# A change to a kernel

A Trainium2 kernel in raw Bass for eight cores. Each change is traced through the code before it is run; then its result is given, and at the end why.

## The inputs

From the reference program:

~~~python
D_MODEL = 1024
BATCH = 1
SEQ = 512
DEPTH = 2
GRID_W = 64
CTX_LEN = 256
N_MIXERS = 4
MIX_CONV = 0
MIX_POOL = 1
MIX_MLA = 2
MIX_CHUNK = 3
BRANCH = D_MODEL
EPS = 1e-6
CONV_WIDTH = 31
POOL_WINDOWS = (2, 4, 8, 16)
POOL_GROUP = BRANCH // len(POOL_WINDOWS)
MLA_HEADS = D_MODEL // 128
MLA_NOPE = 128
MLA_ROPE = 64
MLA_V = 128
MLA_Q_RANK = 3 * D_MODEL // 8
MLA_KV_RANK = D_MODEL // 4
MLA_KVC = MLA_KV_RANK + MLA_ROPE
MLA_SCALE = (MLA_NOPE + MLA_ROPE) ** -0.5
ROPE_THETA = 10000.0
Q_BLOCK = 128
CHUNK = 128
CHUNK_GROUPS = 8
CHUNK_GC = BRANCH // CHUNK_GROUPS
DEPTH_2 = 1
SB_HEADS = 16
SB_HEAD_DIM = 64
SB_WIDTH = SB_HEADS * SB_HEAD_DIM
RET_HEADS = 4
RET_QK_DIM = 256
RET_V_DIM = 2 * RET_QK_DIM
RET_QK_WIDTH = RET_HEADS * RET_QK_DIM
RET_V_WIDTH = RET_HEADS * RET_V_DIM
N_BRANCH = 2
BLOCK = 128
D_FF = -(-8 * D_MODEL // (3 * 256)) * 256
ROPE_BASE = 10000.0
N_MOD = 6
IN_WIDTH = 3 * SB_WIDTH + 2 * RET_QK_WIDTH + 2 * RET_V_WIDTH + N_BRANCH * D_MODEL
def setup_inputs(seed=0):
    out = dict(first_inputs(seed))
    for name, value in second_inputs(seed + 1).items():
        if name != "x":
            out[name + "_2"] = value
    return out
def setup_inputs(seed=0):
    import zlib
    import numpy as np
    out = dict(_drawn_inputs(seed))
    spreads = {}
    factors = {'norm_g': 3.2,
     'b_mod': 5.792,
     'cv_db': 8.0,
     'cv_ln_g': 7.122,
     'cv_ln_b': 8.0,
     'pl_scale': 5.311,
     'g_norm1_2': 13.561,
     'b_branch_2': 62.926,
     'g_norm2_2': 13.07,
     'g_final_2': 8.145}
    for name, (base, spread) in spreads.items():
        noise = np.random.default_rng([zlib.crc32(name.encode()), seed]).standard_normal(out[name].shape)
        drawn = base * np.exp(spread * noise) if base else spread * noise
        out[name] = jnp.asarray(drawn.astype(out[name].dtype))
    for name, factor in factors.items():
        out[name] = (out[name] * factor).astype(out[name].dtype)
    return out
~~~

## The kernel

This version passes the check below. Parts that the changes do not touch are left out, as marked.

~~~python
from contextlib import ExitStack
import numpy as np
import concourse.bass as bass
from concourse import mybir
P = 128
N_CORES = 8
D = 1024
T = 512
OWN = T // N_CORES
KB = D // P
TB = T // P
TILE_W = 256
# ... lines 13 to 25 left out
GROUPS = 4
# ... lines 27 to 35 left out
N_SB = N_POOL_OUT + 4
WIDE = ("sk", "sv", "rk")
STEPS = ("own_h", "late", "late_sum", "late_turn", "pick_h", "split", "scores", "after", "attend", "gain2", "rope", "gates", "ret_scores", "turn_h", "mix_h", "drain", "head_squares",
         "head_norm", "norm2", "final")
def plan():
    items = [("pick_h",), ("sk", 0), ("own_h",), ("sv", 0), ("late_sum", 3), ("sq", 0), ("late_turn", 8), ("split", 2), ("sq", 1), ("br", 0), ("scores", 0), ("late", 2)]
    fill = [("br", 1), ("br", 2), ("br", 3), ("rg", 0), ("rg", 1), ("rg", 2)]
    for g in range(GROUPS - 1):
        items += [("split", 2 * g + 3), ("late", 2), ("sk", g + 1), ("late", 2), ("after", g), fill[2 * g], ("attend", g)]
        items += [("split", 2 * g + 4), ("late", 2), ("sv", g + 1), fill[2 * g + 1], ("late_sum", 4 + g), ("scores", g + 1), ("late_turn", 9 + g)]
        items += [("late", 2)] if g < 2 else []
    items += [("rope",), ("gain2",), ("split", 9), ("rk", 0), ("after", 3), ("rq", 0), ("attend", 3), ("gates", "br")]
    items += [("split", 10), ("rk", 1), ("psb", 0), ("rq", 1), ("rg", 3), ("ret_scores", 0), ("split", 11), ("rk", 2), ("psb", 1)]
    items += [("rk", 3), ("ret_scores", 1), ("ret_scores", 2), ("turn_h", 0), ("ret_scores", 3)] + [("turn_h", q) for q in range(1, 4)]
    items += [("mix_h", q) for q in range(4)]
    items += [("rv", 0), ("gates", "rg"), ("rv", 1), ("head_squares", 0), ("rv", 2), ("head_squares", 1), ("head_norm", 0),
              ("rv", 3), ("head_squares", 2), ("head_norm", 1), ("drain",), ("head_squares", 3), ("head_norm", 2),
              ("pret", 0, 0), ("head_norm", 3), ("pret", 1, 0), ("pret", 0, 1), ("pret", 1, 1), ("drain",)]
    items += [("out", 0), ("out", 1), ("drain",), ("norm2",)]
    items += [("ff", j) for j in range(FFB // 2)]
    items += [("ffo", u, i) for u in range(2) for i in range(3)] + [("drain",), ("final",)]
    return items
PLAN = plan()
TILES = [(item, part) for item in PLAN if item[0] not in STEPS for part in range(1 if item[0] in WIDE else 2)]
N_TILES = N_SB + len(TILES)
TILE_NO = {item: N_SB + i for i, (item, part) in enumerate(TILES) if part == 0}
WIDE_NO = {item: w for w, item in enumerate(i for i in PLAN if i[0] in WIDE)}
WIDE_TILE = [TILE_NO[item] for item in WIDE_NO]
PARTS = {"pret": 2, "ffo": 3}
def unit_of(item):
    return item[:2] if item[0] in PARTS else item
def is_first(item):
    return item[0] not in PARTS or item[2] == 0
def is_last(item):
    return item[0] not in PARTS or item[2] == PARTS[item[0]] - 1
UNIT_NO = {}
for _item in PLAN:
    if _item[0] not in WIDE and _item[0] not in STEPS and is_last(_item):
        UNIT_NO[unit_of(_item)] = len(UNIT_NO)
N_BANKS = 4
UNIT_BANK, UNIT_BEFORE, _in_bank = {}, {}, {}
for _item in PLAN:
    _u = unit_of(_item)
    if _item[0] not in WIDE and _item[0] not in STEPS and is_first(_item):
        _order = sorted(range(N_BANKS if UNIT_NO[_u] >= UNIT_NO[("rv", 0)] else 2), key=lambda i: _in_bank.get(i, -1))
        if _item[0] == "sq":
            _order = [2 + _item[1]]
        UNIT_BANK[_u], UNIT_BEFORE[_u] = _order[0], _in_bank.get(_order[0])
        _in_bank[_order[0]] = UNIT_NO[_u]
OWN_KB = KB // 2
def own_blocks(item, part):
    kb = FFB - 2 * KB if item[0] == "ffo" and is_last(item) else KB
    return min(OWN_KB, kb - OWN_KB * part)
def tile_floats(n):
    if n < N_SB or TILES[n - N_SB][0][0] in WIDE:
        return KB * TILE_W
    return own_blocks(*TILES[n - N_SB]) * 2 * TILE_W
RAW_SLOTS = 17
# ... lines 94 to 104 stand in the diff
def chunk_tile(chunk):
    return 2 + (chunk - N_FIRST) // 4
def raw_slot(n):
    return RAW_SLOT[n]
DMA_LOW = tuple(range(N_CONV + 3, N_CONV + 12))
RAW_USE, RAW_BEFORE = [], []
_uses = {}
for _n in range(N_TILES):
    _slot = raw_slot(_n)
    RAW_BEFORE.append(_uses[_slot][-1] if _slot in _uses else None)
    _uses.setdefault(_slot, []).append(_n)
    RAW_USE.append(len(_uses[_slot]))
MOD_G = 512
N_MOD_GROUPS = 12 * D // MOD_G
MOD_CHUNKS = 4
N_CHUNKS = MOD_CHUNKS * N_MOD_GROUPS
FIRST_GROUPS = 4
N_FIRST = MOD_CHUNKS * FIRST_GROUPS
FIRST_RING = 8
CHUNK_RING = 3
EARLY_RING = 5
MOD_SETS = ((0, 1), (1, 1), (2, 1), (3, 1), (4, 2), (6, 4), (10, 2), (12, 4), (16, 2), (18, 2), (20, 2), (22, 2))
MAX_SET = 4
M_CONV_GATE, M_POOL_NORM, M_POOL_GATE, M_MIX_NORM = (i + 1 for i in range(4, 8))
LATE_GROUP = 10
N_EARLY = MOD_CHUNKS * LATE_GROUP
N_LATE = N_CHUNKS - N_EARLY
def reads_of(g):
    return MOD_CHUNKS * g if g <= LATE_GROUP else N_EARLY + (g - LATE_GROUP) // 2
def set_of(g):
    return max(i for i, (first, _) in enumerate(MOD_SETS) if first <= g)
PAD_C = 31
PAD_W = 2 * PAD_C + 1
COLS = {}
_at = 0
for _name, _n in (("norm_g", 16), ("b_mod", 48), ("b_ada", 48), ("cv_db", 8), ("cv_ln_g", 8),
                  ("cv_ln_b", 8), ("pl_scale", 8), ("g_norm1", 8), ("g_norm2", 8), ("g_final", 8),
                  ("b_branch", 16), ("c", 8), ("c_2", 8), ("dw", 8 * CONV_W)):
    COLS[_name] = _at
    _at += _n
N_COLS = _at
C_MEAN, C_EYE, C_NTRI, C_NONE, C_POOL = (P * i for i in range(5))
C_SEL = C_POOL + 4 * 16
N_CONST = C_SEL + 2 * MAX_SET
O_SEL = 0
O_MASK = O_SEL + N_CORES
O_ROPE = O_MASK + TB * OWN
N_OWN_CONST = O_ROPE + 2 * OWN
def build_program(nc, w_stream, mod_stream, x_in, cols_in, const_in, rope_in, own_in, decay_in, out):
    with ExitStack() as ctx:
# ... lines 155 to 160 left out
        def sem(name):
            return ctx.enter_context(nc.semaphore(name))
        K = 1024
# ... lines 164 to 234 left out
        sbk = blocks(place("sbk", v1, 2 * T, F32), T)
# ... lines 236 to 244 left out
        rk = [blocks(place(f"rk_{i}", v1 + 4 * K * i, 2 * T, F32), T) for i in range(2)]
# ... lines 246 to 259 left out
        ps = ctx.enter_context(nc.psum_tensor("ps", [P, 2, 2, T], F32))
        at_ps = ctx.enter_context(nc.psum_tensor("at_ps", [P, 4, T], F32))
        ps_tok = ps[:, :, :, :].rearrange("p s m (h c) -> p s (m h) c", c=TILE_W)
        own_ps = [ps[:, s, m, 0:TILE_W] for s in (1, 0) for m in range(2)]
# ... lines 264 to 268 left out
        hk_banks = [[at_ps[:, r, :] for r in range(2)] if q == 2 else [ps[:, 0, r, :] for r in range(2)] for q in range(4)]
# ... lines 270 to 307 left out
        kv_first, kv_second, sbq_done = sem("kv_first_half"), sem("kv_second_half"), sem("sbq_done")
        z_done, stick_step, stick_ln = sem("z_done"), sem("stick_step"), sem("stick_ln")
        sp_split, after_done, a_exp = sem("sp_split"), sem("after_done"), sem("a_exp")
# ... lines 311 to 350 left out
            return first_chunk[c % FIRST_RING // 4][:, c % 4]
        def set_ps(n):
            return at_ps[:, 3, TILE_W:TILE_W + 4 * n].rearrange("p (s h i) -> p s h i", s=2, h=2)
        def set_cols(t, first, n):
            if first < FIRST_GROUPS:
                return t[:, 0:16].rearrange("p (h k) -> p k h", h=2)[:, 2 * first:2 * first + 2, :].unsqueeze(3)
            return t[:, 4 * first:4 * (first + n)].rearrange("p (i h s) -> p s h i", h=2, s=2)
        def out_bank(n):
            return 1 - n % 2 if n >= N_POOL_OUT else n % 2
        GRP_OUT = [ps[:, 0, m, :] for m in range(2)] + [at_ps[:, i, :] for i in range(4)] + [ps[:, 1, m, :] for m in range(2)]
        HALF = (slice(0, TILE_W), slice(TILE_W, T))
        def last_out(n, h):
            return [ps[:, out_bank(n), m, 0:TILE_W] if h == 0 else at_ps[:, 1 + m, 0:TILE_W] for m in range(2)]
        def last_stat(n, h):
            return at_ps[:, 0, 0:TILE_W] if h == 0 else ps[:, out_bank(n), 0, TILE_W:T]
        def raw_free(engine, n):
            if n < N_SB:
                split_done(engine, n)
            elif n in WIDE_TILE:
                split_done(engine, N_SB + WIDE_TILE.index(n))
            else:
                engine.wait_ge(tile_done, n + 1)
        slot_opens = {2: (h_lo_ready, 8 * 4), 3: (h_lo_ready, 8 * 5), 4: (h_lo_ready, 8 * 5), 5: (x_picked, N_CORES), 6: (x_picked, N_CORES)}
        slot_opens |= {i: (tile_done, TILE_NO[("rk", 2 + i % 2)] + 1) for i in range(7, 11)}
        slot_opens |= {i: (hk_turned, KB) for i in range(11, 15)}
        slot_opens |= {15: (s_decayed, RET_HEADS), 16: (mix_done, KB // 2)}
        block = ctx.enter_context(nc.Block())
        @block.sync
        def _(sp):
            sp.dma_start(cols[:, :], cols_in).then_inc(cols_in_s, 16)
            sp.dma_start(x_sb[:, 0:2, :], x_in[:, 0:2, :]).then_inc(x_in_s[0], 16)
            sp.dma_start(c_stage[:, :], const_in).then_inc(const_in_s, 16)
            for i in range(1, 4):
                sp.dma_start(x_sb[:, 2 * i:2 * i + 2, :], x_in[:, 2 * i:2 * i + 2, :]).then_inc(x_in_s[i], 16)
            def first_half(n):
                sp.dma_start(raw_at[n][:, 0:1024], w_stream[n, :, 0:1024]).then_inc(first_w_in[n], 16)
            def second_half(n):
                sp.dma_start(raw_at[n][:, 1024:2048], w_stream[n, :, 1024:2048]).then_inc(w_landed[n], 16)
            first_half(0)
            for c in range(N_FIRST):
                if c == 2 * MOD_CHUNKS:
                    first_half(1)
                if c == 3 * MOD_CHUNKS:
                    second_half(0)
                    second_half(1)
                if c >= FIRST_RING:
                    sp.wait_ge(mod_read, c - FIRST_RING + 1)
                sp.dma_start(first_slot(c), mod_stream[c // MOD_CHUNKS, c % MOD_CHUNKS]).then_inc(first_in[c % FIRST_RING], 16)
# ... lines 399 to 405 stand in the diff
                sp.dma_start(raw_at[slot][:, 0:floats], w_stream[n, :, 0:floats]).then_inc(w_landed[slot], 16)
            def load_chunk(c):
                slot = (c - N_FIRST) % EARLY_RING
                if c >= N_FIRST + EARLY_RING:
                    sp.wait_ge(mod_read, c - EARLY_RING + 1)
                else:
                    sp.wait_ge(mods_ready, FIRST_GROUPS)
                sp.dma_start(early_chunk[slot], mod_stream[c // MOD_CHUNKS, c % MOD_CHUNKS]).then_inc(chunk_in[slot], 16)
            load(2)
            load(3)
            for c in range(N_FIRST, N_FIRST + EARLY_RING):
                load_chunk(c)
            for n in range(4, N_TILES):
                load(n)
                for c in range(N_FIRST, N_EARLY - EARLY_RING):
                    if chunk_tile(c) == n - 2:
                        load_chunk(c + EARLY_RING)
        @block.gpsimd
        def _(pool):
            nc.gpsimd.memset(csil[:, :, :], 0.0).then_inc(csil_zeroed, 1)
            nc.gpsimd.memset(one_col[:, :], 0.0).then_inc(one_col_done, 1)
            pool.wait_ge(one_col_done, 1)
            nc.gpsimd.memset(one_col[:, PAD_C:PAD_C + 1], 1.0).then_inc(one_col_done, 1)
            for i, n in enumerate(DMA_LOW):
                pool.wait_ge(w_negated, i + 1)
                pool.dma_start(w_lo[:, n % 2].bitcast(F32), w_raw[:, n % 2], accum_op=ALU.add).then_inc(lo_added[n % 2], 16)
            for c in range(N_EARLY, N_CHUNKS):
                slot = (c - N_FIRST) % CHUNK_RING
                if c >= N_EARLY + CHUNK_RING:
                    pool.wait_ge(late_step, c - CHUNK_RING - N_EARLY + 1)
                else:
                    pool.wait_ge(mod_read, N_EARLY)
                pool.dma_start(mod_chunk[:, slot], mod_stream[c // MOD_CHUNKS, c % MOD_CHUNKS]).then_inc(late_in[slot], 16)
        @block.tensor
        def _(pe):
            def three(out_ap, a_hi, a_lo, b_hi, b_lo, start, stop, inc=None):
                nc.tensor.matmul(out_ap, a_hi, b_hi, start=start, stop=False, skip_group_check=True)
                nc.tensor.matmul(out_ap, a_hi, b_lo, start=False, stop=False, skip_group_check=True)
                last = nc.tensor.matmul(out_ap, a_lo, b_hi, start=False, stop=stop, skip_group_check=True)
                if inc is not None:
                    last.then_inc(inc, 1)
            def split_ready(n):
                high_done(pe, n)
                split_done(pe, n)
            def tile(n, slot, src_hi, src_lo, before_block=None, ks=range(KB), first=True, last=True, finish=True,
                     quarter=None, half_done=None, every=4):
                bank = out_bank(n)
                if n != 2:
                    split_ready(n)
                if before_block is None:
# ... lines 456 to 458 left out
                for i, (m, k) in enumerate(steps):
                    if before_block is not None and m == 0:
                        before_block(k)
                    if quarter is not None and i and i % every == 0:
# ... lines 463 to 465 left out
                    three(ps[:, bank, m, :], w_hi[:, slot, k, c], w_lo[:, slot, k, c], src_hi[:, k, :], src_lo[:, k, :],
                          first and k == ks[0], last and k == ks[-1], inc)
                if quarter is not None:
                    quarter(True)
            def tile_lows_last(n, quarter, src_hi=h_hi, src_lo=h_lo):
                bank, slot = out_bank(n), n % 2
                high_done(pe, n)
                steps = [(m, k) for m in range(2) for k in range(KB)]
                for i, (m, k) in enumerate(steps):
# ... lines 475 to 477 left out
                    for part in (src_hi, src_lo):
                        nc.tensor.matmul(ps[:, bank, m, :], w_hi[:, slot, k, c], part[:, k, :], start=k == 0 and part is src_hi, stop=False,
                                         skip_group_check=True)
                split_done(pe, n)
                for i, (m, k) in enumerate(steps):
# ... lines 483 to 485 left out
                    last = nc.tensor.matmul(ps[:, bank, m, :], w_lo[:, slot, k, c], src_hi[:, k, :], start=False, stop=k == KB - 1,
# ... lines 487 to 514 left out
            def tile_by_halves(u, n, slot, between, m_done, amid=None):
                for h in range(2):
                    if h and amid is not None:
                        amid()
                    for k in range(KB):
                        pe.wait_ge(*((h_lo_ready, 8 * FILL[u] + k + 1) if h else (lo_half, 8 * (u - 2) + k + 1)))
                        for m in range(2):
                            c = slice(P * m, P * m + P)
                            three(ps[:, 0, m, HALF[h]], w_hi[:, slot, k, c], w_lo[:, slot, k, c], h_hi[:, k, HALF[h]], h_lo[:, k, HALF[h]],
# ... lines 524 to 533 left out
            def mod_step(c):
# ... lines 535 to 540 left out
                else:
                    slot, use = (c - N_FIRST) % EARLY_RING, (c - N_FIRST) // EARLY_RING
                    chunk = early_chunk[slot]
                    pe.wait_ge(chunk_in[slot], 16 * use + 16)
# ... lines 545 to 585 left out
            def late_quarters(n, quarter=None):
                count = [0]
                def step(last=False):
                    if quarter is not None:
# ... lines 590 to 623 left out
            def first_block(n, k):
# ... lines 625 to 630 left out
                for m in range(2):
                    c = slice(P * m, P * m + P)
                    three(ps[:, n, m, :], w_hi[:, n, k, c], w_lo[:, n, k, c], h_hi[:, k, :], h_lo[:, k, :], k == 0, k == KB - 1,
# ... lines 634 to 692 left out
            def square_all(last=False):
                if not squared:
                    for k in range(KB):
                        norm_stat(1, k)
                    squared.append(True)
# ... lines 698 to 731 left out
            def own_item(item, src, src0, ready):
                bank, before = UNIT_BANK[unit_of(item)], UNIT_BEFORE[unit_of(item)]
                if item[0] == "sq" and item[1] == 0:
                    pe.wait_ge(kv_first, 1)
                    pe.wait_ge(kv_second, 1)
                elif item == ("br", 0):
                    pe.wait_ge(kv_first, 2)
                    pe.wait_ge(kv_second, 2)
                if is_first(item) and before is not None:
                    pe.wait_ge(y_copied, before + 1)
                for part in range(2):
                    n = TILE_NO[item] + part
                    pe.wait_ge(w_landed[raw_slot(n)], 16 * RAW_USE[n])
                    blocks_here = own_blocks(item, part)
                    for kk in range(blocks_here):
                        k = OWN_KB * part + kk
                        if ready is not None:
# ... lines 749 to 759 left out
            def first_value_highs():
                high_done(pe, N_SB + 1)
                pe.wait_ge(root_ready, 4)
                for tb in range(2):
                    c = slice(P * tb, P * tb + P)
                    for k in range(KB):
                        for part in (h_hi, h_lo):
                            nc.tensor.matmul(ps_tok[:, 1, tb, :], part[:, k, c], w_hi[:, 0, k, :],
                                             start=tb == 0 and k == 0 and part is h_hi, stop=False, skip_group_check=True)
# ... lines 769 to 781 left out
            def wide_tile(item, between):
                kind, i, w = item[0], item[1], WIDE_NO[item]
                split_ready(N_SB + w)
                if kind == "rk" and i:
                    pe.wait_ge(rot_read, i)
                elif w > 1:
                    pe.wait_ge(kv_first, w)
                    pe.wait_ge(kv_second, w)
# ... lines 790 to 793 left out
                if item == ("sv", 0):
                    first_value_rest(between)
                    return
                if item == ("sk", 1):
                    pe.wait_ge(y_copied, UNIT_NO[("sq", 1)] + 1)
                for m, k in [(m, k) for m in range(2) for k in range(KB)]:
                    inc = (tile_done if m else block_done) if k == KB - 1 else None
                    if kind == "sv":
                        continue
                    c = slice(P * m, P * m + P)
                    three(ps[:, 0, m, :], hi[:, k, c], lo[:, k, c], h_hi[:, k, :], h_lo[:, k, :], k == 0, k == KB - 1, inc)
                    if m == 0 and k == KB - 1:
                        between()
                if kind == "sv":
# ... lines 808 to 815 left out
            def scores(g):
                pe.wait_ge(kv_first, 2 * g + 1)
                pe.wait_ge(kv_second, 2 * g + 1)
# ... lines 819 to 821 left out
                for j in range(TB):
                    c = slice(P * j, P * j + P)
                    for p in range(2):
                        nc.tensor.matmul(z_ps[:, j, P * p:P * p + P], sbk[:, p, c], sbq[:, 2 * g + p, :],
# ... lines 826 to 829 left out
            def subtract_after(g):
# ... lines 831 to 836 left out
                last.then_inc(after_done, 1)
            def attend(g):
                pe.wait_ge(a_exp, g + 1)
                pe.wait_ge(kv_first, 2 * g + 2)
                pe.wait_ge(kv_second, 2 * g + 2)
# ... lines 842 to 849 left out
            def ret_scores(h):
                pe.wait_ge(rk_done, 2 * h + 2)
                pe.wait_ge(rq_done, 2 * (h // 2) + 2)
                if h == 0:
                    pe.wait_ge(a_exp, GROUPS)
                elif h >= 2:
                    pe.wait_ge(s_decayed, h - 1)
                for j in range(TB):
                    for c in range(2):
                        k = slice(P * j, P * j + P)
                        last = nc.tensor.matmul(at_ps[:, h % 2, OWN * j:OWN * j + OWN], rk[h % 2][:, c, k], rq[:, h, c, :],
                                                start=j == 0 and c == 0, stop=j == TB - 1 and c == 1, skip_group_check=True)
                last.then_inc(s_done, 1)
            def turn_h(q):
# ... lines 864 to 871 left out
                for r in range(2):
                    bank = hk_banks[q][r]
                    for i in range(4):
                        tb, c = 2 * r + i // 2, i % 2
                        for part in (h_hi, h_lo):
                            last = nc.tensor.matmul(bank[:, P * i:P * i + P], part[:, 2 * q + c, P * tb:P * tb + P], eye_r[:, :],
                                                    start=i == 0 and part is h_hi, stop=i == 3 and part is h_lo, skip_group_check=True)
                    last.then_inc(hk_turned, 1)
            def mix_h(q):
                pe.wait_ge(hk_first, q + 1)
                pe.wait_ge(hk_second, q + 1)
                if q == 0:
                    pe.wait_ge(s_decayed, RET_HEADS)
                    pe.wait_ge(o_copied, 2 * GROUPS)
# ... lines 886 to 915 left out
            def own_source(kind, item):
                if kind in ("sq", "br", "rq", "rg"):
                    return h_own, 0, (h_own_ready, 1)
                if kind == "psb":
                    return osb, 0, (o_copied, 2 * GROUPS)
# ... lines 921 to 930 left out
            def flush():
                if pending is not None:
                    turn(pending)
            for item in PLAN:
# ... lines 935 to 938 left out
                elif kind not in STEPS:
                    src, src0, ready = own_source(kind, item)
                    if ready is not None:
# ... lines 942 to 970 left out
        def _(act):
            def split(n, slot):
                act.wait_ge(w_landed[slot], (n - slot) * 8 + 16)
                if n in DMA_LOW:
                    nc.scalar.activation(w_lo[:, slot], w_raw[:, slot], ACT.Copy, scale=-1.0).then_inc(w_negated, 1)
                nc.scalar.activation(w_hi[:, slot], w_raw[:, slot], ACT.Copy).then_inc(w_hi_done, 1)
            def done(n):
                act.wait_ge(tile_done, n + 1)
            def squares(u, k, src, dst=None, inc=sq_ready):
# ... lines 980 to 985 left out
                nc.scalar.activation(sq[:, k % SQ_RING, :] if dst is None else dst, src, ACT.Square).then_inc(inc, 1)
# ... lines 987 to 994 left out
            def norm_hi(u, n_free, ks=range(KB)):
                r, part = SHIFT[u]
                idx = NORM_NO[u]
                if n_free:
                    done(n_free - 1)
# ... lines 1000 to 1004 left out
            def update_steps(n0, u):
                for j in range(3):
                    done(n0 + j)
# ... lines 1008 to 1013 left out
            def norm_by_halves(n, u):
# ... lines 1015 to 1041 left out
                done(n)
# ... lines 1043 to 1045 left out
            def copy_set(i):
# ... lines 1047 to 1049 left out
                nc.scalar.activation(mod_copy[:, :], at_ps[:, 3, 0:TILE_W], ACT.Copy).then_inc(mod_copied, 1)
            def take_set(i):
                first, n = MOD_SETS[i]
                act.wait_ge(mod_summed, i + 1)
                nc.scalar.activation(set_cols(mods, first, n), set_ps(n), ACT.Copy).then_inc(mods_ready, 1)
# ... lines 1055 to 1064 left out
            def first_hi(n):
                act.wait_ge(first_w_in[n], 16)
                nc.scalar.activation(w_hi[:, n, 0:4], w_raw[:, n, 0:4], ACT.Copy).then_inc(first_w_hi, 1)
            def second_hi(n):
                act.wait_ge(w_landed[n], 16)
                nc.scalar.activation(w_hi[:, n, 4:8], w_raw[:, n, 4:8], ACT.Copy).then_inc(w_hi_done, 1)
# ... lines 1071 to 1084 left out
            for j in range(4):
                n = N_CONV + 2 * j
                done(n)
                if j:
                    act.wait_ge(y_ready, 2 * j)
                else:
                    act.wait_ge(w_landed[0], 32)
                    nc.scalar.activation(w_hi[:, 0, 0:4], w_raw[:, 0, 0:4], ACT.Copy).then_inc(first_w_hi, 1)
                    act.wait_ge(h_lo_ready, 8)
                nc.scalar.activation(sa[:, 0:2, :], ps[:, n % 2], ACT.Copy).then_inc(a_copied, 1)
                if j:
                    split(n + 2, n % 2)
                else:
                    nc.scalar.activation(w_hi[:, 0, 4:8], w_raw[:, 0, 4:8], ACT.Copy).then_inc(w_hi_done, 1)
                done(n + 1)
                nc.scalar.activation(sa[:, 2:4, :], ps[:, (n + 1) % 2], ACT.Sigmoid).then_inc(sig_ready, 1)
# ... lines 1101 to 1108 left out
                for m in range(2):
                    for i in range(PE_TAPS[j]):
                        c = COLS["dw"] + CONV_W * (2 * j + m) + CONV_W - PE_TAPS[j] + i
                        last = nc.scalar.activation(diag[:, diag_at[j % 2] + PE_TAPS[j] * m + i, :],
                                                    eye_r[:, :].bitcast(F32), ACT.Copy, scale=cols[:, c:c + 1])
# ... lines 1114 to 1118 left out
            def gate(j):
                n = N_CONV + 8 + j
                done(n)
                nc.scalar.activation(gs_sb[:, 2 * j:2 * j + 2, :], ps[:, n % 2], ACT.Silu).then_inc(gs_ready, 1)
# ... lines 1123 to 1134 left out
            for k in range(KB):
                if k + 1 < KB:
                    ln_activate(k + 1)
                act.wait_ge(ln_y, k + 1)
                nc.scalar.activation(g_hi[:, k, :], y_sb[:, k, :], ACT.Copy).then_inc(h_hi_ready, 1)
                if k == 3:
                    gate(3)
            update_steps(N_CONV_OUT, 2)
            act.wait_ge(pads_done, 2)
            for j in range(4):
                n = N_POOL + j
                done(n)
                if j:
                    act.wait_ge(g_lo_ready, 2 * j)
                nc.scalar.activation(vpad[:, :, POOL_PAD:POOL_PAD + T], ps[:, n % 2], ACT.Copy).then_inc(v_copied, 1)
                split(n + 2, n % 2)
                for m in range(2):
                    act.wait_ge(pooled, 2 * j + m + 1)
                    nc.scalar.activation(g_hi[:, 2 * j + m, :], pool_b[:, m, 0:T], ACT.Copy).then_inc(g_hi_ready, 1)
                if j == 0:
                    copy_set(6)
                elif j == 2:
                    take_set(6)
            for j in range(4):
                n = N_POOL + 4 + j
                done(n)
                if j == 3:
                    copy_set(7)
                nc.scalar.activation(gs_sb[:, 2 * j:2 * j + 2, :], ps[:, n % 2], ACT.Silu).then_inc(gs_ready, 1)
                split(n + 2, n % 2)
                if j == 3:
                    take_set(7)
            for k in range(KB):
                act.wait_ge(grp_y, k + 1)
                nc.scalar.activation(h_hi[:, k, :], sa[:, k % 4, :], ACT.Copy).then_inc(h_hi_ready, 1)
            done(N_GRP)
            split(N_GRP + 2, N_GRP % 2)
            update_steps(N_POOL_OUT, 3)
            def wide_split(w):
                n = WIDE_TILE[w]
                done(WIDE_TILE[w - 2])
                act.wait_ge(w_landed[raw_slot(n)], 16 * RAW_USE[n])
                nc.scalar.activation(w_hi[:, (w + 1) % 2], raw_wide[raw_slot(n)], ACT.Copy).then_inc(w_hi_done, 1)
            def wide_first(item):
                kind, i, w = item[0], item[1], WIDE_NO[item]
                if kind == "rk":
                    return
                act.wait_ge(block_done, w + 1)
                if i:
# ... lines 1184 to 1189 stand in the diff
                u = UNIT_NO[unit_of(item)]
                if u >= 2:
                    act.wait_ge(y_turned, u - 1)
                nc.scalar.activation(y_copy[:, u % 2, :], own_ps[UNIT_BANK[unit_of(item)]], ACT.Copy).then_inc(y_copied, 1)
            def own_rest(item):
                kind, i, u = item[0], item[1], UNIT_NO[unit_of(item)]
                if kind == "ff":
                    act.wait_ge(y_turned, u + 1)
                    if i:
                        act.wait_ge(y_taken, u)
                    nc.scalar.activation(f_silu[:, :, :], turn_ps.rearrange("p (c s) t -> p c s t", s=2)[:, :, 0, :],
                                         ACT.Silu).then_inc(f_silu_done, 1)
                elif kind in ("out", "ffo"):
                    act.wait_ge(x_new, (0 if kind == "out" else 2) + i + 1)
                    nc.scalar.activation(t_own[:, 4 * i:4 * i + 4, :], x_own[:, 4 * i:4 * i + 4, :], ACT.Square).then_inc(xo_sq, 1)
                    if kind == "ffo" and i == 0:
                        log_table()
            def softplus_log(g):
                act.wait_ge(z_done, g + 1)
                if g:
                    act.wait_ge(o_done, g)
                nc.scalar.activation(z_tmp[:, :], z_flat, ACT.Abs).then_inc(stick_step, 1)
                act.wait_ge(stick_step, 2 * g + 1)
                nc.scalar.activation(z_tmp[:, :], z_tmp[:, :], ACT.Exp, scale=-1.0).then_inc(stick_step, 1)
                act.wait_ge(stick_step, 2 * g + 2)
                nc.scalar.activation(z_tmp[:, :], z_tmp[:, :], ACT.Ln, bias=1.0).then_inc(stick_ln, 1)
            def attended(g):
                act.wait_ge(o_done, g + 1)
                for half in range(2):
                    r = slice(64 * half, 64 * half + 64)
                    nc.scalar.activation(osb[r, 2 * g:2 * g + 2, :], o_ps[r, :, r], ACT.Copy).then_inc(o_copied, 1)
            def inverse_own(src, dst, scale, stat, count, root, rs_sem):
                act.wait_ge(stat, count)
                nc.scalar.activation(dst, src, ACT.Ln, scale=scale, bias=eps_c[:, 0:1]).then_inc(root, 1)
                act.wait_ge(root, count)
                nc.scalar.activation(dst, dst, ACT.Exp, scale=-0.5).then_inc(rs_sem, 1)
            pending = later = None
            for item in PLAN:
                kind = item[0]
                if kind in WIDE:
                    if pending is not None:
                        own_rest(pending)
                    wide_first(item)
                    pending = None
                    if later is not None:
                        attended(later)
                        later = None
                elif kind not in STEPS:
                    done(TILE_NO[item] + 1)
                    if is_last(item):
                        copy_out(item)
                    if pending is not None:
                        own_rest(pending)
                    pending = item if is_last(item) else None
                    if later is not None:
                        attended(later)
# ... lines 1246 to 1251 stand in the diff
                    elif kind == "late_turn":
                        take_set(item[1])
                    elif kind == "scores":
                        softplus_log(item[1])
                    elif kind == "after":
                        act.wait_ge(after_done, item[1] + 1)
                        nc.scalar.activation(z_tmp[:, :], z_flat, ACT.Exp).then_inc(a_exp, 1)
                    elif kind == "attend":
                        later = item[1]
                    elif kind == "rope":
                        act.wait_ge(mods_ready, len(MOD_SETS))
                        act.dma_start(rope, rope_in).then_inc(rope_in_s, 16)
                        act.dma_start(decay, decay_in).then_inc(decay_in_s, 16)
                    elif kind == "turn_h":
                        q = item[1]
                        act.wait_ge(hk_turned, 2 * q + 1)
                        nc.scalar.activation(hk[q][:, 0:2, :].rearrange("p j d -> p (j d)"), hk_banks[q][0],
                                             ACT.Copy).then_inc(hk_first, 1)
                    elif kind == "mix_h":
                        q = item[1]
                        act.wait_ge(mix_done, q + 1)
                        nc.scalar.activation(mix[:, 2 * q:2 * q + 2, :, :], mix_bank(q).rearrange("p (k h t) -> p k h t", k=2, t=OWN),
                                             ACT.Copy).then_inc(mix_copied, 1)
                    elif kind == "gates" and item[1] == "br":
                        act.wait_ge(y_taken, UNIT_NO[("br", 3)] + 1)
                        nc.scalar.activation(gates[:, :, :], gates[:, :, :], ACT.Sigmoid).then_inc(gates_done, 1)
                    elif kind == "gates":
                        act.wait_ge(y_taken, UNIT_NO[("rg", 3)] + 1)
                        nc.scalar.activation(rg[:, :, :], rg[:, :, :], ACT.Silu).then_inc(gates_done, 1)
                        log_table()
                    elif kind == "head_squares":
                        h = item[1]
                        act.wait_ge(y_taken, UNIT_NO[("rv", h)] + 1)
                        if h:
                            act.wait_ge(head_stat, h)
                        nc.scalar.activation(head_sq[:, :, :], o_raw[:, 4 * h:4 * h + 4, :], ACT.Square).then_inc(head_sq_done, 1)
                    elif kind == "head_norm":
                        h = item[1]
                        if h:
                            act.wait_ge(ret_gated, h)
                        inverse_own(at_ps[:, h % 2, 0:OWN], rs_head[:, :], 2.0, head_stat, h + 1, head_root, head_rs)
                    elif kind in ("norm2", "final"):
                        i = ("norm2", "final").index(kind)
                        inverse_own(at_ps[:, 2, 0:OWN], rs_own[:, :], 1.0, xo_stat, i + 1, xo_root, xo_rs)
                        if i == 0:
                            nc.scalar.preload_act_table_set("silu_and_others")
                        else:
# ... lines 1299 to 1301 left out
                    elif kind == "drain" and pending is not None:
# ... lines 1303 to 1305 left out
        def _(dve):
            def split(n, slot):
                assert n not in DMA_LOW
                dve.wait_ge(w_hi_done, n + 1)
                nc.vector.tensor_tensor(w_lo[:, slot], w_raw[:, slot], w_hi[:, slot].bitcast(F32), ALU.subtract).then_inc(w_lo_done, 1)
            def done(n):
                dve.wait_ge(tile_done, n + 1)
            def low(dst, src, hi, inc, scale=None):
                if scale is None:
# ... lines 1315 to 1343 left out
            def add_squares(u, j):
                before = 5 * (u - 2)
                for k in (2 * j, 2 * j + 1):
                    dve.wait_ge(sq_ready, 8 * u + k + 1)
                    if k == 0:
                        continue
# ... lines 1350 to 1372 left out
            def update_steps(n0, u, gate, x0, late_ops):
                r, part = GATE[gate]
                dve.wait_ge(mods_ready, {"conv": M_CONV_GATE, "pool": M_POOL_GATE}[gate])
                for j in range(3):
# ... lines 1377 to 1379 left out
                    for m in range(2):
                        done(n)
                        k = 2 * j + m
                        c = mod_col(r, part, k)
                        nc.vector.scalar_tensor_tensor(x_sb[:, k, :], ps[:, out_bank(n), m, :], mods[:, c:c + 1], x_sb[:, k, :],
# ... lines 1385 to 1480 left out
            for j in range(4):
# ... lines 1482 to 1486 left out
                done(n + 1)
# ... lines 1488 to 1503 left out
            done(N_CONV_OUT - 2)
# ... lines 1505 to 1533 left out
            for j in range(4):
                n = N_POOL + j
                win = 2 << j
                done(n)
# ... lines 1538 to 1547 left out
                assert src is pool_a
# ... lines 1549 to 1570 left out
            for j in range(4):
                n = N_POOL + 4 + j
                done(n)
# ... lines 1574 to 1577 left out
            def group_y(k):
                if k == 7:
                    done(N_GRP)
# ... lines 1581 to 1591 left out
            done(N_GRP - 1)
# ... lines 1593 to 1598 left out
            step = [0]
            def mark(op):
                op.then_inc(own_step, 1)
                step[0] += 1
            def settle():
                dve.wait_ge(own_step, step[0])
            dve.wait_ge(own_in_s, 16)
            mark(nc.vector.tensor_copy(mask_r[:, :, :], own_const[:, O_MASK:O_MASK + TB * OWN].rearrange("p (j t) -> p j t", t=OWN)))
            mark(nc.vector.memset(sbq[:, :, :], 0.0))
            settle()
            def pick_x():
                for c in range(N_CORES):
                    src, sel = x_sb[:, :, OWN * c:OWN * c + OWN], own_const[:, O_SEL + c:O_SEL + c + 1]
                    if c == 0:
                        nc.vector.tensor_scalar(x_own[:, :, :], src, sel, None, ALU.mult).then_inc(x_picked, 1)
                    else:
                        dve.wait_ge(x_picked, c)
                        nc.vector.scalar_tensor_tensor(x_own[:, :, :], src, sel, x_own[:, :, :], ALU.mult, ALU.add).then_inc(x_picked, 1)
            def own_h():
                for c in range(N_CORES):
                    src, sel = rs[:, OWN * c:OWN * c + OWN], own_const[:, O_SEL + c:O_SEL + c + 1]
                    if c == 0:
                        nc.vector.tensor_scalar(rs_own[:, :], src, sel, None, ALU.mult).then_inc(rs_picked, 1)
                    else:
                        dve.wait_ge(rs_picked, c)
                        nc.vector.scalar_tensor_tensor(rs_own[:, :], src, sel, rs_own[:, :], ALU.mult, ALU.add).then_inc(rs_picked, 1)
                dve.wait_ge(x_picked, N_CORES)
                mark(nc.vector.tensor_tensor(x_gain[:, :, :], x_own[:, :, :], along(gp[:, :], OWN), ALU.mult))
                dve.wait_ge(rs_picked, N_CORES)
                settle()
                mark(nc.vector.tensor_tensor(t_own[:, :, :], x_gain[:, :, :], over(rs_own[:, :], KB), ALU.mult))
                settle()
                c = mod_col(SHIFT[3][0], SHIFT[3][1], 0)
                nc.vector.tensor_tensor(h_own[:, :, :], t_own[:, :, :], along(mods[:, c:c + KB], OWN), ALU.add).then_inc(h_own_ready, 1)
            update_steps(N_POOL_OUT, 3, "pool", 8, (3, 3, 0))
            dve.wait_ge(x_updated, 2 * KB)
            def wide_split(w):
                slot = raw_slot(WIDE_TILE[w])
                dve.wait_ge(w_hi_done, N_SB + w + 1)
                nc.vector.tensor_tensor(w_lo[:, (w + 1) % 2], raw_wide[slot], w_hi[:, (w + 1) % 2].bitcast(F32),
                                        ALU.subtract).then_inc(w_lo_done, 1)
            def own_shift(shift_col):
                halves = [slice(KB // 2 * i, KB // 2 * i + KB // 2) for i in range(2)]
                for i, ks in enumerate(halves):
                    mark(nc.vector.tensor_tensor(t_own[:, ks, :], x_gain[:, ks, :], over(rs_own[:, :], KB // 2), ALU.mult))
                settle()
                for i, ks in enumerate(halves):
# ... lines 1646 to 1651 stand in the diff
                        dve.wait_ge(rope_in_s, 16)
                    a, b, cos, sin = ps[:, 0, 0, :], ps[:, 0, 1, :], rope[:, 0, :], rope[:, 1, :]
                    mark(nc.vector.tensor_tensor(rt[:, 0, :], a, cos, ALU.mult))
                    mark(nc.vector.tensor_tensor(rt[:, 2, :], b, sin, ALU.mult))
                    mark(nc.vector.tensor_tensor(rt[:, 1, :], a, sin, ALU.mult))
                    nc.vector.tensor_tensor(rt[:, 3, :], b, cos, ALU.mult).then_inc(rot_read, 1)
                    settle()
                    dve.wait_ge(*((z_done, GROUPS), (o_done, GROUPS), (s_done, 1), (s_done, 2))[i])
                    nc.vector.tensor_tensor(rk[i % 2][:, 0, :], rt[:, 0, :], rt[:, 2, :], ALU.subtract).then_inc(rk_done, 1)
                    dve.wait_ge(rot_read, i + 1)
                    nc.vector.tensor_tensor(rk[i % 2][:, 1, :], rt[:, 1, :], rt[:, 3, :], ALU.add).then_inc(rk_done, 1)
                    dve.wait_ge(rk_done, 2 * i + 2)
                    return
                if i:
                    dve.wait_ge(z_done if kind == "sk" else o_done, i)
                if kind == "sk":
                    nc.vector.tensor_copy(sbk[:, 1, :], ps[:, 0, 1, :]).then_inc(kv_second, 1)
                else:
                    nc.vector.tensor_copy(sbv[:, 2:4, :], ps_tok[:, 0 if i else 1, 2:4, :]).then_inc(kv_second, 1)
            def update_own(u, i, gate):
                c = mod_col(gate[0], gate[1], 4 * i)
                bs = slice(4 * i, 4 * i + 4)
                nc.vector.tensor_tensor(y_sum[:, u % 2], turn_ps, along(mods[:, c:c + 4], OWN), ALU.mult).then_inc(y_taken, 1)
                dve.wait_ge(y_taken, u + 1)
                nc.vector.tensor_tensor(x_own[:, bs, :], x_own[:, bs, :], y_sum[:, u % 2], ALU.add).then_inc(x_new, 1)
                dve.wait_ge(x_new, (0 if gate == GATE_OUT else 2) + i + 1)
                g = COLS["g_final"] + 4 * i
                gain_col = gp2[:, bs] if gate == GATE_OUT else cols[:, g:g + 4]
                mark(nc.vector.tensor_tensor(x_gain[:, bs, :], x_own[:, bs, :], along(gain_col, OWN), ALU.mult))
            def take(item):
                kind, i, u = item[0], item[1], UNIT_NO[unit_of(item)]
                turned = turn_ps
                bs = slice(4 * i, 4 * i + 4)
                dve.wait_ge(y_turned, u + 1)
                if kind == "br":
                    c = COLS["b_branch"] + 4 * i
                    nc.vector.tensor_tensor(gates[:, bs, :], turned, along(cols[:, c:c + 4], OWN), ALU.add).then_inc(y_taken, 1)
                elif kind == "rg":
                    nc.vector.tensor_copy(rg[:, bs, :], turned).then_inc(y_taken, 1)
                elif kind == "rv":
                    nc.vector.tensor_copy(o_raw[:, bs, :], turned).then_inc(y_taken, 1)
                elif kind == "sq":
                    for half in range(2):
                        r = slice(64 * half, 64 * half + 64)
                        nc.vector.tensor_scalar(sbq[r, bs, r], turned[r], SB_SCALE, None, ALU.mult).then_inc((sbq_done, y_taken)[half], 1)
                elif kind == "rq":
                    for s in range(2):
# ... lines 1699 to 1705 left out
                elif kind == "psb":
# ... lines 1707 to 1734 left out
            for item in PLAN:
                kind = item[0]
                if kind in WIDE:
                    if pending is not None:
# ... lines 1739 to 1741 left out
                elif kind not in STEPS:
                    if pending is not None:
                        take(pending)
                    pending = item if is_last(item) else None
                else:
# ... lines 1747 to 1783 left out
                    elif kind == "drain" and pending is not None:
# ... lines 1785 to 1793 left out
def _shape_constants():
# ... lines 1795 to 1815 left out
    for c in range(N_CORES):
# ... lines 1817 to 1821 left out
        own.append(np.ascontiguousarray(np.concatenate([sel, mask, (f(RK_SCALE) * rope[:, :, mine]).reshape(P, -1)], axis=1)))
        d = np.where(diff >= 0, np.exp(np.maximum(diff, 0)[None] * log_gamma[:, None, None]), 0).astype(f)
        decay.append(np.ascontiguousarray(d.reshape(RET_HEADS, TB, P, OWN).transpose(2, 0, 1, 3)))
    return const, rope, own, decay
def kernel(**inputs):
# ... lines 1827 to 1841 left out
    by_kind = {kind: w_in[:, p:q] for kind, p, q in zip(("sq", "sk", "sv", "rq", "rk", "rv", "rg", "br"), cuts[:-1], cuts[1:])}
    by_kind |= {"psb": a["w_proj_sb_2"][0], "out": a["w_out_2"][0], "pret": a["w_proj_ret_2"][0], "ffo": a["w_ffn_out_2"][0]}
    wide_tiles = {kind: _weight_tiles(by_kind[kind]) for kind in WIDE}
    for item, part in TILES:
        kind, j = item[:2]
        if kind in WIDE:
            tiles.append(wide_tiles[kind][j].reshape(P, -1))
            continue
# ... lines 1850 to 1859 left out
        tiles.append(tile.reshape(P, -1))
# ... lines 1861 to 1887 left out
~~~

## The check

Each version is built for the chip and then run in the instruction-level simulator with its race detector on. The run must end, and the outputs must be finite and agree with the reference within bounds. A version can fail by a data race, a semaphore race, a deadlock, NaN or inf, wrong values, a read of memory that it has not written, or a refusal by the build. The simulator fills memory that was never written with NaN and refuses most reads of bytes that still belong to an earlier tile.

## Change 1, to the kernel above

~~~diff
--- before.py
+++ after.py
@@ -94,11 +94,16 @@
 FIRST_SLOTS = (2, 1, 3, 4, 0, 5, 6)
 def after_tile(item):
     return TILE_NO[item] + (0 if item[0] in WIDE else 1)
-SLOT_OPENS = {after_tile(("rk", 2)) + 8: (8, 10), after_tile(("rk", 3)) + 10: (7, 9), after_tile(("rk", 3)) + 12: (15, 11, 12, 13, 14),
-              after_tile(("rk", 3)) + 17: (16,)}
+SLOT_OPENS = {after_tile(("rk", 2)) + 9: (8, 10), after_tile(("rk", 3)) + 11: (7, 9), after_tile(("rk", 3)) + 13: (15, 11, 12, 13, 14),
+              after_tile(("rk", 3)) + 18: (16,)}
+LENT_TILE = TILE_NO[("psb", 1)]
+LENT_SLOT = 16
 RAW_SLOT = [n % 2 for n in range(N_SB + 2)]
 _order = list(FIRST_SLOTS)
 for _n in range(N_SB + 2, N_TILES):
+    if _n == LENT_TILE:
+        RAW_SLOT.append(LENT_SLOT)
+        continue
     _order = list(SLOT_OPENS.get(_n, ())) + _order
     RAW_SLOT.append(_order[0])
     _order = _order[1:] + _order[:1]
@@ -399,7 +404,11 @@
             sp.dma_start(own_const[:, :], own_in).then_inc(own_in_s, 16)
             def load(n):
                 slot, floats = raw_slot(n), tile_floats(n)
-                if RAW_BEFORE[n] is not None:
+                if n == LENT_TILE:
+                    sp.wait_ge(after_done, GROUPS)
+                elif RAW_BEFORE[n] == LENT_TILE:
+                    sp.wait_ge(*slot_opens[slot])
+                elif RAW_BEFORE[n] is not None:
                     raw_free(sp, RAW_BEFORE[n])
                 else:
                     sp.wait_ge(*slot_opens[slot])
@@ -1184,6 +1193,9 @@
                     act.wait_ge(z_done if kind == "sk" else o_done, i)
                 if kind == "sk":
                     nc.scalar.activation(sbk[:, 0, :], ps[:, 0, 0, :], ACT.Copy).then_inc(kv_first, 1)
+                    if i == 0:
+                        done(WIDE_TILE[w])
+                        nc.scalar.activation(sbk[:, 1, :], ps[:, 0, 1, :], ACT.Copy).then_inc(kv_second, 1)
                 else:
                     nc.scalar.activation(sbv[:, 0:2, :], ps_tok[:, 0 if i else 1, 0:2, :], ACT.Copy).then_inc(kv_first, 1)
             def copy_out(item):
@@ -1246,6 +1258,9 @@
                         later = None
                 else:
                     if kind == "split":
+                        if item[1] == 10 and later is not None:
+                            attended(later)
+                            later = None
                         wide_split(item[1])
                     elif kind == "late_sum":
                         copy_set(set_of(LATE_GROUP + 2 * item[1]))
@@ -1646,6 +1661,10 @@
                     nc.vector.tensor_tensor(h_own[:, ks, :], t_own[:, ks, :], along(shift_col[:, ks], OWN), ALU.add).then_inc(h_ffn_ready, 1)
             def wide_second(item):
                 kind, i, w = item[0], item[1], WIDE_NO[item]
+                if item == ("sk", 0):
+                    return
+                if item == ("sv", 0):
+                    dve.wait_ge(kv_second, 1)
                 done(WIDE_TILE[w])
                 if kind == "rk":
                     if i == 0:
~~~

### Trace

1. The diff by hunk.
 - Slot table: the `SLOT_OPENS` keys move by one. `LENT_TILE = TILE_NO[("psb", 1)]` takes `LENT_SLOT = 16` outside the ring. Touched: `RAW_SLOT`, `RAW_USE`, `RAW_BEFORE`.
 - `load(n)`: the lent tile waits `after_done` 4. The next tile in slot 16 waits `slot_opens[16]`.
 - ACT `wide_first`: for ("sk", 0) it also copies `ps[:, 0, 1, :]` to `sbk[:, 1, :]` and increments `kv_second`.
 - ACT loop: at ("split", 10) a pending `attended(later)` runs before `wide_split(10)`. Touched: `o_ps`, `osb`, `o_copied`.
 - DVE `wide_second`: returns for ("sk", 0), and waits `kv_second` 1 for ("sv", 0).

2. Ring arithmetic. Let R be the tile number of rk 2. Then psb 1 is R+1 and R+2, rk 3 is R+3, rv 0 is R+4 and R+5. Backwards from R: rg 3 is R-1 and R-2, rq 1 is R-3 and R-4, psb 0 is R-5 and R-6. The ring has seven slots. Before the change R+1 took the slot of R-6. Now R+1 takes slot 16, R+2 takes the slot of R-6, and R+3 takes that of R-5. Does any later tile get a slot twice or too early? `RAW_BEFORE` is rebuilt from `raw_slot(_n)`, and `load` waits `raw_free` on that exact predecessor. The keys become R+9 and rk 3+11, +13, +18, which keeps the insertions in the same place of the shortened sequence. No key equals R+1, so the `continue` skips no insertion. Closed.

3. Counts on slot 16. First use is the lent tile, so `RAW_USE` is 1 and PE waits 16. The next use is rk 3+18, the second part of ("out", 0) (rv fills +1 to +8, pret +9 to +16, out 0 +17 and +18). Its `RAW_USE` is 2 and PE waits 32. Can the second load's increments meet the first wait? The second load waits `slot_opens[16]`, that is `mix_done` 4. PE issues psb 1 before `mix_h`, and the Trainium skill's TensorE page says matmuls complete in program order, so `mix_done` 4 follows the last read of the lent tile. Both the overwrite and the semaphore use are ordered. Closed.

4. Deadlock through SP. SP loads in order, so it stops at R+1 until `after_done` reaches 4. ("after", 3) stands between rk 0 and rq 0 in `PLAN`, and PE needs no tile beyond R+1 to get there. Loads before R+1 wait on tiles used earlier or, at a slot's first use, on earlier work (`slot_opens`). ("out", 0) waits `mix_done` 4, and `mix_h` stands before ("rv", 0). No cycle.

5. Is the memory of slot 16 idle from `after_done` 4 until psb 1 is read? The placement lines are left out. Printed: `rk_0` and `rk_1` lie at `v1` and `v1 + 4K`, 4 KiB each, over `sbk` and the range after it, and slot 15 opens at `s_decayed` 4. A tile is 2048 floats, 8 KiB. The chosen wait is the end of PE's `subtract_after(3)`, which fits a region read only by those matmuls. The exponential that ACT writes to `z_tmp` comes after that wait, so `z_tmp` in the region would race. So would the decayed scores, because `ret_scores` 0 precedes psb 1. A `hk` buffer there would be safe: its copies wait `hk_turned`, which PE raises after psb 1. The printed lines do not decide which holds; this stays an open risk, with no overlap shown.

6. The moved sk 0 copy. ACT waits `block_done` 1 and copies half 0, then runs `done(WIDE_TILE[0])` and reads `ps[:, 0, 1, :]`. Does PE need a later ACT step to finish sk 0? The first split in `PLAN` is split 2, after sv 0 and sq 0, so the splits of tiles 0 and 1 do not stand behind this wait. Whatever `between` holds for sk 0 is not printed, but no own item is pending yet, as sk 0 is the first matmul item. No cycle in printed code.

7. Bank safety of that copy. Its source is bank `ps[:, 0, 1]`, complete at `tile_done`. PE next writes sv 0 into `ps_tok[:, 1, ...]`, the other pair. ("sq", 0) writes `own_ps[2]`, which is `ps[:, 0, 0]`, after `kv_first` 1 and `kv_second` 1. ("sq", 1) uses `own_ps[3]`, `ps[:, 0, 1]`, later on PE. DVE no longer reads the bank. No collision. ACT may read PSUM and write an SBUF destination, so the operands are legal.

8. `kv_second` now has two incrementers. Could DVE's sv 0 increment meet a wait for 1 meant for sk 0? DVE runs `dve.wait_ge(kv_second, 1)` before its copy, so its increment can only be the second. PE's waits for 1 and for 2 (`("br", 0)`) keep their meaning. At sk 1 DVE waits `z_done` 1 before it writes `sbk[:, 1, :]`; `scores(0)` waited `kv_second` 1, so ACT's write, PE's read and DVE's write are chained.

9. The dropped `done` on DVE. `own_h` may now run while PE is in sk 0. It writes `rs_own`, `x_gain`, `t_own` and `h_own`; PE reads `h_hi`, `h_lo`, `w_hi` and `w_lo`. `own_h` takes its data from `x_own`, `rs`, `gp` and `mods`, none produced by sk 0. The sv 0 half still calls `done(WIDE_TILE[1])`. `sbk[:, 1]` was previously written by DVE, so could older DVE reads of those bytes be unfinished? `tile_done` for sk 0 needs all `h_lo` blocks, a late DVE product, and ACT's half 0 copy already sits in the adjacent bytes. Nothing printed contradicts it.

10. `attended(3)` earlier. ("attend", 3) sets `later = 3`; ("gates", "br") is a step that leaves it; at split 10 ACT waits `o_done` 4. PE's `attend(3)` needs `a_exp` 4, raised by ACT at ("after", 3), the two kv semaphores at 8, and `o_copied` 6. None depends on split 10, whose first consumer is rk 2. `later = None` prevents a second run at rk 1, so `o_copied` still ends at 8, the value that psb and `mix_h` wait for. Groups 0 to 2 do not meet split 10. The `sq` units and rq 0 were already copied out, so PE's turn is not held. The o bank is read earlier than before, and only after `o_done`. Closed.

11. `rk` copies: DVE waits `o_done` 4 before writing `rk[1]`, so the earlier ACT read of `o_ps` changes nothing there. `wide_split(10)` still waits rk 0's `tile_done` and its own `w_landed`. rk 3 lands in a ring slot among 0 to 6. Which slots `raw_wide` covers is not printed; wide tiles already rotate through the ring.

12. Forecast. No printed fault in counts, order or cycles. The riskiest new access is the lent load into slot 16; it is guarded by `sp.wait_ge(after_done, GROUPS)` on the front side and by PE order with `mix_done` 4 on the back. If something else lives there meanwhile, a data race would be the first failure. The consistent one-step shift of the keys speaks for a pass.

Verdict before the run: it passes the check (chance of passing: 77 in 100).

### Result

The version passed the check.

## Why change 1 passed

A near version failed with a semaphore race:

~~~text
SemaphoreRace: PE (I-2902) waits for semaphore $209 kv_second_half >= 1, which can be met by Activation (I-5457) (incremented it to 1) and also by DVE (I-6904) (incremented it to 2): on hardware the wait may pass after either.
~~~

From that version to this one:

~~~diff
--- before.py
+++ after.py
@@ -1664,4 +1664,6 @@
                 if item == ("sk", 0):
                     return
+                if item == ("sv", 0):
+                    dve.wait_ge(kv_second, 1)
                 done(WIDE_TILE[w])
                 if kind == "rk":
~~~

`kv_second` had one incrementer, DVE. Change 1 gives its first count to ACT, which copies `sbk[:, 1, :]` for ("sk", 0) after `done(WIDE_TILE[w])`. DVE keeps the count for ("sv", 0). Its own `done` for sv 0 orders it after PE's matmuls of that tile, but not after ACT's copy. The line that keeps the two apart is `dve.wait_ge(kv_second, 1)`: DVE cannot add its count before ACT's has landed. So 1 means sk 0's second half and 2 means sv 0's as well.

The near version lacks exactly that line. Its message says that PE (I-2902), waiting for `kv_second_half` >= 1, can be met by Activation (I-5457) and also by DVE (I-6904). The PE wait is likely the one before ("sq", 0), which protects the bank `ps[:, 0, 0]` and its neighbour; the message does not name the item. That a wait must not be satisfiable by either of two unordered increments is the checker's rule, as the message states it. If DVE came first, PE could pass with ACT's read of `ps[:, 0, 1, :]` unfinished (not run).

The lent slot is held by `sp.wait_ge(after_done, GROUPS)` in front and `mix_done` 4 behind. The passing run reports no conflict there.

The trace in hindsight. The forecast was right. Step 8 decided it: it asked whether DVE's increment could meet the wait meant for sk 0 and closed that with `dve.wait_ge(kv_second, 1)`, the line that the near version lacks. Step 5 left open what else lives in slot 16's bytes, because the placement lines are left out; the pass settles that for the simulator. Step 6 left `between` for sk 0 unseen, step 9 closed on "Nothing printed contradicts it", and step 11 did not see which slots `raw_wide` covers; the pass settles these in the simulator too. None of it settles anything on a chip.

To carry over. When one of a semaphore's increments moves to another engine, check that each increment which a wait does not count is ordered after that wait or after the increments that the wait counts, so that each waited value has one meaning.
